# A change to a kernel

A Trainium2 kernel in Tile. Each change is traced through the code before it is run; then its result is given, and at the end why.

## The inputs

From the reference program:

~~~python
D_MODEL = 1024
BATCH = 1
SEQ = 256
DEPTH = 2
MLA_HEADS = 8
MLA_NOPE = 64
MLA_ROPE = 32
MLA_V = 64
MLA_Q_RANK = 256
MLA_KV_RANK = 128
Q_BLOCK = 128
CONV_CH = 512
CONV_WIDTH = 31
RET_HEADS = 4
RET_DK = 128
RET_DV = 256
RET_CHUNK = 128
FFN_HIDDEN = -(-8 * D_MODEL // (3 * 256)) * 256
N_BRANCH = 3
ROPE_BASE = 10000.0
EPS = 1e-6
IN_SPLITS = (MLA_Q_RANK, MLA_KV_RANK, MLA_ROPE, 2 * CONV_CH,
             RET_HEADS * RET_DK, RET_HEADS * RET_DK, RET_HEADS * RET_DV, RET_HEADS * RET_DV,
             N_BRANCH * D_MODEL)
IN_COLS = (MLA_Q_RANK + MLA_KV_RANK + MLA_ROPE + 2 * CONV_CH + 2 * RET_HEADS * RET_DK
           + 2 * RET_HEADS * RET_DV + N_BRANCH * D_MODEL)
kernel_name = "hybrid_mla_conformer_retention_encoder"
~~~

The reference program's inputs, by name, type and shape:

~~~text
x: float32 [1, 256, 1024]
positions: int32 [1, 256]
ln_mix_pre: float32 [2, 1024]
ln_mix_post: float32 [2, 1024]
ln_ffn_pre: float32 [2, 1024]
ln_ffn_post: float32 [2, 1024]
w_in: float32 [2, 1024, 7584]
mla_q_norm: float32 [2, 256]
mla_w_uq: float32 [2, 256, 768]
mla_kv_norm: float32 [2, 128]
mla_w_ukv: float32 [2, 128, 1024]
mla_w_o: float32 [2, 512, 1024]
conv_w_dw: float32 [2, 31, 512]
conv_b_dw: float32 [2, 512]
conv_ln_g: float32 [2, 512]
conv_ln_b: float32 [2, 512]
conv_w_pw: float32 [2, 512, 1024]
ret_decay_logits: float32 [2, 2, 4]
ret_gn_g: float32 [2, 1024]
ret_w_o: float32 [2, 1024, 1024]
w_out: float32 [2, 1024, 1024]
ffn_w_gate: float32 [2, 1024, 2816]
ffn_w_up: float32 [2, 1024, 2816]
ffn_w_down: float32 [2, 2816, 1024]
~~~

## The kernel

This version passes the check below.

~~~python
from contextlib import ExitStack
import concourse.bass as bass
import concourse.tile as tile
from concourse import mybir
from concourse.masks import make_identity
from concourse._compat import with_exitstack
F32 = mybir.dt.float32
F32R = mybir.dt.float32r
BF16 = mybir.dt.bfloat16
I32 = mybir.dt.int32
AF = mybir.ActivationFunctionType
ALU = mybir.AluOpType
AX = mybir.AxisListType
P = 128
D = 1024
SEQ = 256
NB = SEQ // P
DEPTH = 2
KT = D // P
LAG = 5
N_BRANCH = 3
VD = 7
NOPS = 0
TAPS = 1
NHI = 8
NLO = 8
NRAW = 4
WARM = 10
FFN = 2816
FT = FFN // P
EPS = 1e-6
MH, NOPE, ROPE, MV = 8, 64, 32, 64
QK = NOPE + ROPE
QR, KVR = 256, 128
RH, DK, DV = 4, 128, 256
CH, CW = 512, 31
PADW = SEQ + CW - 1
C_A = 0
C_CONV = QR + KVR + ROPE
C_RQ = C_CONV + 2 * CH
C_RK = C_RQ + RH * DK
C_RV = C_RK + RH * DK
C_RG = C_RV + RH * DV
C_GATE = C_RG + RH * DV
INV2PI = 0.15915494309189535
MAGIC = 12582912.0
PI = 3.1415925
TWO_PI_1 = 6.28125
TWO_PI_2 = 0.00193500518798828125
TWO_PI_3 = 3.0199159819567e-07
@with_exitstack
def tile_hybrid_encoder(
    ctx: ExitStack,
    tc: tile.TileContext,
    x: bass.AP,
    positions: bass.AP,
    ln_mix_pre: bass.AP,
    ln_mix_post: bass.AP,
    ln_ffn_pre: bass.AP,
    ln_ffn_post: bass.AP,
    w_in: bass.AP,
    mla_q_norm: bass.AP,
    mla_w_uq: bass.AP,
    mla_kv_norm: bass.AP,
    mla_w_ukv: bass.AP,
    mla_w_o: bass.AP,
    conv_w_dw: bass.AP,
    conv_b_dw: bass.AP,
    conv_ln_g: bass.AP,
    conv_ln_b: bass.AP,
    conv_w_pw: bass.AP,
    ret_decay_logits: bass.AP,
    ret_gn_g: bass.AP,
    ret_w_o: bass.AP,
    w_out: bass.AP,
    ffn_w_gate: bass.AP,
    ffn_w_up: bass.AP,
    ffn_w_down: bass.AP,
    inv_col: bass.AP,
    inv_row: bass.AP,
    rel: bass.AP,
    out: bass.AP,
):
    nc = tc.nc
    V, S, G, T = nc.vector, nc.scalar, nc.gpsimd, nc.tensor
    cst = ctx.enter_context(tc.tile_pool(name="cst", bufs=1))
    wp = ctx.enter_context(tc.tile_pool(name="wp", bufs=8))
    act = ctx.enter_context(tc.tile_pool(name="act", bufs=1))
    sm = ctx.enter_context(tc.tile_pool(name="sm", bufs=5))
    pacc = ctx.enter_context(tc.tile_pool(name="pacc", bufs=4, space=bass.MemoryType.PSUM))
    ptp = ctx.enter_context(tc.tile_pool(name="ptp", bufs=4, space=bass.MemoryType.PSUM))
    def big(name, dt=F32):
        return act.tile([P, 2048], dt, tag="big", name=name, bufs=8)
    def mid(name):
        return act.tile([P, 1024], F32, tag="mid", name=name, bufs=7)
    def half(name):
        return act.tile([P, 512], F32, tag="half", name=name, bufs=7)
    def acc():
        return pacc.tile([P, 512], F32, tag="acc", name="acc")
    def tp():
        return ptp.tile([P, 512], F32, tag="tp", name="tp")
    xs = cst.tile([P, NB, D], F32, tag="xs", name="xs")
    grow1 = mid("grow1")
    nc.sync.dma_start(grow1[0:1, :], ln_mix_pre[0:1, :])
    nc.sync.dma_start(xs[:, 0, :], x[0, 0:P, :])
    ones = cst.tile([1, P], F32, tag="ones", name="ones")
    V.memset(ones, 1.0)
    warm = act.tile([P, 512], BF16, tag="half", name="warm", bufs=7)
    G.memset(warm, 0.0)
    pw = tp()
    gfirst = [acc() for _ in range(2)]
    for i in range(WARM):
        T.matmul(pw, warm[:, :P], warm, start=True, stop=True)
        if i == 3:
            for c in range(2):
                T.matmul(gfirst[c], ones, grow1[0:1, c * 512:(c + 1) * 512], start=True, stop=True)
    ident = cst.tile([P, P], F32, tag="ident", name="ident")
    make_identity(nc, ident)
    nhalf = cst.tile([P, 8], F32, tag="nhalf", name="nhalf")
    G.memset(nhalf, -0.5)
    def rsqrt_eps(out_ap, var_ap):
        G.tensor_scalar(out_ap, var_ap, EPS, None, op0=ALU.add)
        G.tensor_tensor(out_ap, out_ap, nhalf[:, 0:out_ap.shape[-1]], op=ALU.pow)
    def rsqrt_sum(rs, ss):
        G.tensor_scalar(rs, ss[:, 1:2], ss[:, 0:1], EPS, op0=ALU.add, op1=ALU.add)
        G.tensor_tensor(rs, rs, nhalf[:, 0:1], op=ALU.pow)
    vec_steps = []
    pe_steps = []
    def nop():
        pass
    def drain(q, n=None):
        n = len(q) if n is None else min(n, len(q))
        for _ in range(n):
            q.pop(0)()
    def hi_tile():
        return wp.tile([P, 1024], F32R, tag="whi", name="whi", bufs=NHI)
    def lo_tile():
        return wp.tile([P, 1024], F32R, tag="wlo", name="wlo", bufs=NLO)
    def wraw(src, k, c):
        raw = wp.tile([P, 1024], F32, tag="raw", name="raw", bufs=NRAW)
        nc.sync.dma_start(raw[:, :k * c].rearrange("p (k c) -> p k c", k=k),
                          src.rearrange("(k p) c -> p k c", p=P))
        return raw
    def wunit(src, k, c):
        n = k * c
        raw = wraw(src, k, c)[:, :n]
        hi = hi_tile()[:, :n]
        S.copy(hi, raw)
        lo = lo_tile()[:, :n]
        V.tensor_sub(lo, raw, hi.bitcast(F32))
        drain(vec_steps, TAPS)
        return tuple(t.rearrange("p (k c) -> p k c", k=k) for t in (hi, lo))
    def split(hi, lo, src):
        S.copy(hi, src)
        V.tensor_sub(lo, src, hi.bitcast(F32))
    def mm3(o, lh, ll, rh, rl, start, stop):
        T.matmul(o, lh, rh, start=start, stop=False)
        T.matmul(o, lh, rl, start=False, stop=False)
        T.matmul(o, ll, rh, start=False, stop=stop)
    def tok_mm(o, a, b, k0, unit, k, first, last):
        ah, al = a
        wh, wl = unit
        for i in range(k):
            sl = slice(b * P, (b + 1) * P)
            mm3(o, ah[:, k0 + i, sl], al[:, k0 + i, sl], wh[:, i, :], wl[:, i, :],
                first and i == 0, last and i == k - 1)
    def tok_group(w, col, c, a, evac):
        units = [wunit(w[2 * i * P:(2 * i + 2) * P, col:col + c], 2, c) for i in range(4)]
        banks = [acc() for _ in range(NB)]
        for i in range(4):
            for b in range(NB):
                tok_mm(banks[b][:, :c], a, b, 2 * i, units[i], 2, i == 0, i == 3)
            if i == 3:
                for b in range(NB):
                    evac(b, banks[b])
            drain(pe_steps, 1)
    def feat_group(w, col, a, nk, evac):
        ah, al = a
        units = [wunit(w[k0 * P:(k0 + 4) * P, col:col + 256], 4, 256) for k0 in range(0, nk, 4)]
        ps = acc()
        pv = ps.rearrange("p (j n) -> p j n", j=2)
        for j in range(2):
            for k in range(nk):
                wh, wl = units[k // 4]
                js = slice(j * P, (j + 1) * P)
                mm3(pv[:, j, :], wh[:, k % 4, js], wl[:, k % 4, js], ah[:, k, :], al[:, k, :],
                    k == 0, k == nk - 1)
            if j == 1:
                evac(ps)
            if j == 1 or nk == KT:
                drain(pe_steps, 1)
    def gain_tile(src):
        t = mid("gain")
        nc.sync.dma_start(t, src.partition_broadcast(P))
        return t
    def halves():
        return [slice(c * 512, (c + 1) * 512) for c in range(2)]
    def new_hT():
        return tuple(big(n, F32R).rearrange("p (k n) -> p k n", k=KT) for n in ("hTh", "hTl"))
    def pre_norm(b, hn, ss, gain, hT):
        rs = sm.tile([P, 1], F32, tag="rs", name="rs")
        rsqrt_sum(rs, ss)
        for c, cs in enumerate(halves()):
            V.scalar_tensor_tensor(hn[:, cs], xs[:, b, cs], rs, gain[c], op0=ALU.mult, op1=ALU.mult)
        def transposes():
            for c in range(2):
                ps = tp()
                for j in range(4):
                    T.transpose(ps[:, j * P:(j + 1) * P], hn[:, (4 * c + j) * P:(4 * c + j + 1) * P], ident)
                pv = ps.rearrange("p (j n) -> p j n", j=4)
                split(hT[0][:, 4 * c:4 * c + 4, b * P:(b + 1) * P],
                      hT[1][:, 4 * c:4 * c + 4, b * P:(b + 1) * P], pv)
        return transposes
    def first_norm(b, gain, hT):
        hn = mid("hn")
        ss = sm.tile([P, 2], F32, tag="ss2", name="ss2")
        S.activation(hn[:, :512], xs[:, b, :512], AF.Square, scale=1.0 / 32.0, accum_out=ss[:, 0:1])
        V.scalar_tensor_tensor(hn[:, 512:], xs[:, b, 512:], 1.0 / D, xs[:, b, 512:],
                               op0=ALU.mult, op1=ALU.mult, accum_out=ss[:, 1:2])
        pre_norm(b, hn, ss, gain, hT)()
    def boundary(b, banks, gpost, gpre, hT):
        fg = mid("fg")
        ss = sm.tile([P, 2], F32, tag="ss2", name="ss2")
        rs = sm.tile([P, 1], F32, tag="rs", name="rs")
        for c, cs in enumerate(halves()):
            jk = half("junk")
            S.activation(jk, banks[c], AF.Square, scale=1.0 / 32.0, accum_out=ss[:, c:c + 1])
            V.tensor_tensor(fg[:, cs], banks[c], gpost[:, cs], op=ALU.mult)
        rsqrt_sum(rs, ss)
        if hT is not None:
            hn = mid("hn")
            s2 = sm.tile([P, 2], F32, tag="ss2", name="ss2")
        for c, cs in enumerate(halves()):
            V.scalar_tensor_tensor(xs[:, b, cs], fg[:, cs], rs, xs[:, b, cs], op0=ALU.mult, op1=ALU.add)
            if hT is not None:
                S.activation(hn[:, cs], xs[:, b, cs], AF.Square, scale=1.0 / 32.0, accum_out=s2[:, c:c + 1])
            else:
                nc.sync.dma_start(out[0, b * P:(b + 1) * P, cs], xs[:, b, cs])
        return None if hT is None else pre_norm(b, hn, s2, [gpre[:, cs] for cs in halves()], hT)
    HR = ROPE // 2
    NA = SEQ + NB * HR
    cosT = cst.tile([P, NA], F32, tag="cosT", name="cosT")
    sinT = cst.tile([P, NA], F32, tag="sinT", name="sinT")
    cosr = cosT[:, SEQ:].rearrange("p (b n) -> p b n", b=NB)
    sinr = sinT[:, SEQ:].rearrange("p (b n) -> p b n", b=NB)
    cosq = cst.tile([P, NB, HR], F32, tag="cosq", name="cosq")
    sinq = cst.tile([P, NB, HR], F32, tag="sinq", name="sinq")
    lg = cst.tile([P, DEPTH * 2 * RH], F32, tag="lg", name="lg")
    relt = cst.tile([P, 512], F32, tag="relt", name="relt")
    kpad = cst.tile([P, NB, QK], F32, tag="kpad", name="kpad")
    G.memset(kpad, 0.0)
    def setup_tables():
        pos_i = cst.tile([P, NB], I32, tag="posi", name="pos_i")
        nc.sync.dma_start(pos_i, positions.rearrange("o (b p) -> p (o b)", p=P),
                          allow_slow_non_contiguous=True)
        pos_r = act.tile([P, 512], I32, tag="half", name="pos_r", bufs=7)[:, :SEQ]
        nc.sync.dma_start(pos_r, positions[0].partition_broadcast(P))
        inv = half("inv")[:, :HR + 1]
        nc.sync.dma_start(inv[:, :1], inv_col)
        nc.sync.dma_start(inv[:, 1:], inv_row.partition_broadcast(P))
        lgt = half("lgt")
        n = DEPTH * 2 * RH
        xl = lgt[:, 0:n]
        nc.sync.dma_start(xl, ret_decay_logits.rearrange("l t h -> (l t h)").partition_broadcast(P))
        nc.sync.dma_start(relt, rel)
        pos = sm.tile([P, NB], F32, tag="pos", name="pos", bufs=1)
        V.tensor_copy(pos, pos_i)
        av = half("ang")[:, :NA]
        tv = half("tmp")[:, :NA]
        V.tensor_copy(av[:, :SEQ], pos_r)
        V.tensor_scalar(av[:, :SEQ], av[:, :SEQ], inv[:, 0:1], None, op0=ALU.mult)
        for b in range(NB):
            V.tensor_scalar(av[:, SEQ + b * HR:SEQ + (b + 1) * HR], inv[:, 1:], pos[:, b:b + 1], None, op0=ALU.mult)
        for dst, shift, off in ((sinT, 0.0, 0.0), (cosT, 0.25, 1.5707963267948966)):
            V.tensor_scalar(tv, av, INV2PI, shift, op0=ALU.mult, op1=ALU.add)
            V.tensor_scalar(tv, tv, MAGIC, None, op0=ALU.add)
            V.tensor_scalar(tv, tv, MAGIC, None, op0=ALU.subtract)
            V.scalar_tensor_tensor(dst, tv, -TWO_PI_1, av, op0=ALU.mult, op1=ALU.add)
            V.scalar_tensor_tensor(dst, tv, -TWO_PI_2, dst, op0=ALU.mult, op1=ALU.add)
            V.scalar_tensor_tensor(dst, tv, -TWO_PI_3, dst, op0=ALU.mult, op1=ALU.add)
            if off:
                V.tensor_scalar(dst, dst, off, None, op0=ALU.add)
            V.tensor_scalar(dst, dst, PI, -PI, op0=ALU.min, op1=ALU.max)
            S.activation(dst, dst, AF.Sin)
        sc = float(QK) ** -0.5
        V.tensor_scalar(cosq, cosr, sc, None, op0=ALU.mult)
        V.tensor_scalar(sinq, sinr, sc, None, op0=ALU.mult)
        u = lgt[:, 16:32]
        s = lgt[:, 32:48]
        s2 = lgt[:, 48:64]
        q = lgt[:, 64:80]
        V.tensor_scalar(u, xl, -1.0, None, op0=ALU.mult)
        V.tensor_tensor(u, u, xl, op=ALU.min)
        S.activation(u, u, AF.Exp)
        V.tensor_scalar(s, u, 2.0, None, op0=ALU.add)
        V.reciprocal(s, s)
        V.tensor_tensor(s, s, u, op=ALU.mult)
        V.tensor_tensor(s2, s, s, op=ALU.mult)
        V.tensor_scalar(q, s2, 1.0 / 17.0, 1.0 / 15.0, op0=ALU.mult, op1=ALU.add)
        for d in (13.0, 11.0, 9.0, 7.0, 5.0, 3.0, 1.0):
            V.tensor_tensor(q, q, s2, op=ALU.mult)
            V.tensor_scalar(q, q, 1.0 / d, None, op0=ALU.add)
        V.tensor_tensor(q, q, s, op=ALU.mult)
        V.tensor_scalar(xl, xl, 0.0, None, op0=ALU.min)
        V.scalar_tensor_tensor(lg, q, -2.0, xl, op0=ALU.mult, op1=ALU.add)
    def rope(dst, src, c, s, tmp):
        h, n = src.shape[1], src.shape[3]
        V.tensor_tensor(dst, src, c.unsqueeze(1).unsqueeze(1).broadcast_to([P, h, 2, n]), op=ALU.mult)
        sb = s.unsqueeze(1).broadcast_to([P, h, n])
        V.tensor_tensor(tmp[:, :, 0, :], src[:, :, 1, :], sb, op=ALU.mult)
        V.tensor_tensor(tmp[:, :, 1, :], src[:, :, 0, :], sb, op=ALU.mult)
        V.tensor_tensor(dst[:, :, 0, :], dst[:, :, 0, :], tmp[:, :, 0, :], op=ALU.subtract)
        V.tensor_tensor(dst[:, :, 1, :], dst[:, :, 1, :], tmp[:, :, 1, :], op=ALU.add)
    hT = new_hT()
    late = None
    def a_unit(win, i):
        return wunit(win[2 * i * P:(2 * i + 2) * P, C_A:C_CONV], 2, C_CONV)
    first_norm(0, gfirst, hT)
    ua = [a_unit(w_in[0], i) for i in range(2)]
    nc.sync.dma_start(xs[:, 1, :], x[0, P:2 * P, :])
    first_norm(1, gfirst, hT)
    for l in range(DEPTH):
        win = w_in[l]
        if l == 0:
            ua += [a_unit(win, i) for i in range(2, 4)]
        else:
            ua = [a_unit(win, i) for i in range(4)]
        uv = [wunit(win[2 * i * P:(2 * i + 2) * P, C_RV:C_RV + 512], 2, 512) for i in range(4)]
        gqkv = half("gqkv")[:, :QR + KVR]
        nc.sync.dma_start(gqkv[:, :QR], mla_q_norm[l].partition_broadcast(P))
        nc.sync.dma_start(gqkv[:, QR:], mla_kv_norm[l].partition_broadcast(P))
        prow = half("prow")
        nc.sync.dma_start(prow[0:CW, :], conv_w_dw[l])
        nc.sync.dma_start(prow[CW:CW + 1, :], conv_b_dw[l:l + 1, :])
        nc.sync.dma_start(prow[CW + 1:CW + 2, :], conv_ln_g[l:l + 1, :])
        nc.sync.dma_start(prow[CW + 2:CW + 3, :], conv_ln_b[l:l + 1, :])
        grow = act.tile([KT, P], F32, tag="grow", name="grow")
        nc.sync.dma_start(grow, ret_gn_g[l].rearrange("(k p) -> k p", p=P))
        cT = big("cT", F32R)
        cTh, cTl = (cT[:, i * 768:(i + 1) * 768].rearrange("p (k n) -> p k n", k=3) for i in range(2))
        kT = big("kT").rearrange("p (h n) -> p h n", h=MH)
        vrh, vrl = (big(n, F32R).rearrange("p (b n) -> p b n", b=NB) for n in ("vrh", "vrl"))
        rqT = mid("rqT").rearrange("p (h n) -> p h n", h=RH)
        rkT = mid("rkT").rearrange("p (h n) -> p h n", h=RH)
        V4 = "p (h j n) -> p h j n"
        def ret_rope(dstT, g):
            def f(ps):
                pv = ps.rearrange("p (j n) -> p j n", j=2)
                t = half("rt").rearrange("p (j n) -> p j n", j=2)
                d = dstT[:, 2 * g:2 * g + 2, :]
                R = DK // 2
                V.tensor_tensor(d, pv, cosT[:, :SEQ].unsqueeze(1).broadcast_to([P, 2, SEQ]), op=ALU.mult)
                sb = sinT[:, :SEQ].unsqueeze(1).broadcast_to([P, 2, SEQ])
                V.tensor_tensor(t[:R], pv[R:], sb[R:], op=ALU.mult)
                V.tensor_tensor(t[R:], pv[:R], sb[:R], op=ALU.mult)
                V.tensor_tensor(d, d, t, op=ALU.add)
            return f
        def latent(pa, b):
            cn = half("cn")
            ss = sm.tile([P, 2], F32, tag="ss2", name="ss2")
            S.activation(cn[:, :QR], pa[:, :QR], AF.Square, scale=1.0 / 16.0, accum_out=ss[:, 0:1])
            S.activation(cn[:, QR:QR + KVR], pa[:, QR:QR + KVR], AF.Square,
                         scale=float(KVR) ** -0.5, accum_out=ss[:, 1:2])
            rs = sm.tile([P, 2], F32, tag="rs2", name="rs2")
            rsqrt_eps(rs, ss)
            V.scalar_tensor_tensor(cn[:, :QR], pa[:, :QR], rs[:, 0:1], gqkv[:, :QR],
                                   op0=ALU.mult, op1=ALU.mult)
            V.scalar_tensor_tensor(cn[:, QR:QR + KVR], pa[:, QR:QR + KVR], rs[:, 1:2], gqkv[:, QR:],
                                   op0=ALU.mult, op1=ALU.mult)
            tk = sm.tile([P, ROPE], F32, tag="tk", name="tk", bufs=2)
            rope(kpad[:, b, NOPE:].rearrange(V4, h=1, j=2),
                 pa[:, QR + KVR:C_CONV].rearrange(V4, h=1, j=2),
                 cosr[:, b, :], sinr[:, b, :], tk.rearrange(V4, h=1, j=2))
            def f():
                pc = tp()
                for j in range(3):
                    T.transpose(pc[:, j * P:(j + 1) * P], cn[:, j * P:(j + 1) * P], ident)
                T.transpose(pc[:QK, 3 * P:4 * P], kpad[:, b, :], ident)
                S.copy(kT[NOPE:QK, :, b * P:(b + 1) * P],
                       pc[NOPE:QK, 3 * P:4 * P].unsqueeze(1).broadcast_to([ROPE, MH, P]))
                split(cTh[:, :, b * P:(b + 1) * P], cTl[:, :, b * P:(b + 1) * P],
                      pc[:, :3 * P].rearrange("p (j n) -> p j n", j=3))
            return f
        pas = [acc() for _ in range(NB)]
        pvs = [acc() for _ in range(NB)]
        for c, b in ((0, 0), (0, 1), (1, 0), (1, 1)) if l == 0 else ((0, 0), (1, 0), (0, 1), (1, 1)):
            for i in range(4):
                if c == 0:
                    tok_mm(pas[b][:, :C_CONV], hT, b, 2 * i, ua[i], 2, i == 0, i == 3)
                else:
                    tok_mm(pvs[b], hT, b, 2 * i, uv[i], 2, i == 0, i == 3)
                if c == 1 and b == 0 and late is not None and 4 + i == LAG:
                    late()
            if c == 1:
                split(vrh[:, b, :512], vrl[:, b, :512], pvs[b])
        if l == 0:
            setup_tables()
        ccol = act.tile([P, 4, 34], F32, tag="ccol", name="ccol")
        gcol = act.tile([P, KT], F32, tag="gcol", name="gcol")
        def columns():
            pcol = tp()
            for j in range(4):
                T.transpose(pcol[:, j * 34:(j + 1) * 34], prow[0:34, j * P:(j + 1) * P], ident[:34, :34])
            T.transpose(pcol[:, 136:136 + KT], grow, ident[:KT, :KT])
            pcv = pcol[:, :4 * 34].rearrange("p (j n) -> p j n", j=4)
            V.tensor_copy(ccol[:, :, CW:], pcv[:, :, CW:])
            V.tensor_scalar(ccol[:, :, :CW], pcv[:, :, :CW], 0.5, None, op0=ALU.mult)
            V.tensor_copy(gcol, pcol[:, 136:136 + KT])
        pe_steps.append(columns)
        for b in range(NB):
            pe_steps.append(latent(pas[b], b))
        apad = act.tile([P, 4, PADW], F32, tag="apad", name="apad")
        H = CW // 2
        G.memset(apad[:, :, 0:H], 0.0)
        G.memset(apad[:, :, H + SEQ:], 0.0)
        for g in range(2):
            th = half("th")
            feat_group(win, C_CONV + CH + 256 * g, hT, KT,
                       lambda ps: S.activation(th, ps, AF.Tanh, scale=0.5))
            feat_group(win, C_CONV + 256 * g, hT, KT, lambda ps: V.scalar_tensor_tensor(
                apad[:, 2 * g:2 * g + 2, H:H + SEQ], th.rearrange("p (j n) -> p j n", j=2), 1.0,
                ps.rearrange("p (j n) -> p j n", j=2), op0=ALU.add, op1=ALU.mult))
        cacc = mid("cacc").rearrange("p (j n) -> p j n", j=4)
        def tap(j, w):
            def f():
                src = apad[:, j, w:w + SEQ]
                if w == 0:
                    V.tensor_scalar(cacc[:, j, :], src, ccol[:, j, 0:1], ccol[:, j, CW:CW + 1],
                                    op0=ALU.mult, op1=ALU.add)
                else:
                    V.scalar_tensor_tensor(cacc[:, j, :], src, ccol[:, j, w:w + 1], cacc[:, j, :],
                                           op0=ALU.mult, op1=ALU.add)
            return f
        for j in range(4):
            for w in range(CW):
                vec_steps.append(tap(j, w))
        drain(pe_steps)
        qT = big("qT").rearrange("p (h n) -> p h n", h=MH)
        vtok = mid("vtok").rearrange("p (b h d) -> p b h d", b=NB, h=MH)
        QC = MH * QK // 2
        sc = float(QK) ** -0.5
        upe = hi_tile(), lo_tile()
        upv = [t[:, :512].rearrange("p (k h d) -> p k h d", k=2, h=MH) for t in upe]
        un = []
        for c in range(2):
            rv = wraw(mla_w_uq[l][:, c * QC:(c + 1) * QC], 2, QC)[:, :2 * QC].rearrange("p (k h d) -> p k h d", k=2, h=4)
            u = hi_tile(), lo_tile()
            uv = [t[:, :512].rearrange("p (k h d) -> p k h d", k=2, h=4) for t in u]
            for k in range(2):
                split(uv[0][:, k], uv[1][:, k], rv[:, k, :, :NOPE])
                split(upv[0][:, k, 4 * c:4 * c + 4], upv[1][:, k, 4 * c:4 * c + 4], rv[:, k, :, NOPE:])
            un.append([t[:, :512].rearrange("p (k c) -> p k c", k=2) for t in u])
        upe = [t[:, :512].rearrange("p (k c) -> p k c", k=2) for t in upe]
        rv = wraw(mla_w_ukv[l], 1, 1024).rearrange("p (h t d) -> p t h d", h=MH, t=2)
        u = hi_tile(), lo_tile()
        uv = [t.rearrange("p (t h d) -> p t h d", t=2, h=MH) for t in u]
        for t in range(2):
            split(uv[0][:, t], uv[1][:, t], rv[:, t])
        uk, uw = ([t[:, i * 512:(i + 1) * 512].rearrange("p (k c) -> p k c", k=1) for t in u] for i in range(2))
        def up_T(dst, u, ug, a, k0, nk, scale):
            def f():
                pq = acc()
                for j in range(2):
                    for k in range(nk):
                        js = slice(ug * 256 + j * P, ug * 256 + (j + 1) * P)
                        mm3(pq[:, j * SEQ:(j + 1) * SEQ], u[0][:, k, js], u[1][:, k, js],
                            a[0][:, k0 + k, :], a[1][:, k0 + k, :], k == 0, k == nk - 1)
                pv = pq.rearrange("p (j n) -> p j n", j=2)
                for i in range(2):
                    S.activation(dst[:NOPE, i::2, :], pv[i * NOPE:(i + 1) * NOPE], AF.Copy, scale=scale)
            return f
        qpe = half("qpe").rearrange("p (b c) -> p b c", b=NB)
        pq = acc()
        for b in range(NB):
            tok_mm(pq[:, b * 256:(b + 1) * 256], (cTh, cTl), b, 0, upe, 2, True, True)
        for b in range(NB):
            tq = half("tq")[:, :256]
            V5 = "p (h j n) -> p h j n"
            rope(qpe[:, b].rearrange(V5, h=MH, j=2), pq[:, b * 256:(b + 1) * 256].rearrange(V5, h=MH, j=2),
                 cosq[:, b, :], sinq[:, b, :], tq.rearrange(V5, h=MH, j=2))
        for c in range(2):
            up_T(qT[:, 4 * c:4 * c + 4, :], un[c], 0, (cTh, cTl), 0, 2, sc)()
        for c in range(2):
            up_T(kT[:, 4 * c:4 * c + 4, :], uk, c, (cTh, cTl), 2, 1, 1.0)()
        for b in range(NB):
            pk = acc()
            tok_mm(pk, (cTh, cTl), b, 2, uw, 1, True, True)
            S.copy(vtok[:, b].rearrange("p h d -> p (h d)"), pk)
        def qpe_T():
            pt = tp()
            for g in range(2):
                for b in range(NB):
                    T.transpose(pt[:, g * SEQ + b * P:g * SEQ + (b + 1) * P], qpe[:, b, g * P:(g + 1) * P], ident)
            pv = pt.rearrange("p (g n) -> p g n", g=2)
            for i in range(4):
                S.copy(qT[NOPE:QK, i::4, :], pv[i * ROPE:(i + 1) * ROPE])
        pe_steps.append(qpe_T)
        for g in range(2):
            feat_group(win, C_RQ + g * 256, hT, KT, ret_rope(rqT, g))
        for g in range(2):
            feat_group(win, C_RK + g * 256, hT, KT, ret_rope(rkT, g))
        oTr = big("oTr", F32R)
        oTh = oTr[:, :1024].rearrange("p (k n) -> p k n", k=4)
        oTl = oTr[:, 1024:].rearrange("p (k n) -> p k n", k=4)
        NPR = MH // 2
        pTs, pes = {}, {}
        def mla_b(pr):
            def f():
                for b in range(NB):
                    ps = tp()
                    for j in range(2):
                        T.matmul(ps[:, j * SEQ:(j + 1) * SEQ], qT[:QK, 2 * pr + j, b * P:(b + 1) * P],
                                 kT[:QK, 2 * pr + j, :], start=True, stop=True)
                    nm = sm.tile([P, 2], F32, tag="nm", name="nm")
                    V.reduce_max(nm, ps.rearrange("p (j n) -> p j n", j=2), axis=AX.X, negate=True)
                    pe = half("pe")
                    sme = sm.tile([P, 2], F32, tag="sme", name="sme")
                    for j in range(2):
                        js = slice(j * SEQ, (j + 1) * SEQ)
                        S.activation(pe[:, js], ps[:, js], AF.Exp, bias=nm[:, j:j + 1],
                                     accum_out=sme[:, j:j + 1])
                    V.reciprocal(sme, sme)
                    for j in range(2):
                        js = slice(j * SEQ, (j + 1) * SEQ)
                        S.activation(pe[:, js], pe[:, js], AF.Copy, scale=sme[:, j:j + 1])
                    pes[pr, b] = pe
            return f
        def mla_c(pr):
            def f():
                pT = mid("pT").rearrange("p (h k n) -> p h k n", h=2, k=2)
                pTs[pr] = pT
                for b in range(NB):
                    pe = pes.pop((pr, b))
                    pt = tp()
                    for jk in range(4):
                        T.transpose(pt[:, jk * P:(jk + 1) * P], pe[:, jk * P:(jk + 1) * P], ident)
                    S.copy(pT[:, :, :, b * P:(b + 1) * P],
                           pt.rearrange("p (h k n) -> p h k n", h=2, k=2))
            return f
        def mla_d(pr):
            def f():
                pT = pTs.pop(pr)
                po = tp()
                for k in range(NB):
                    for j in range(2):
                        T.matmul(po[64 * j:64 * j + 64, :SEQ], vtok[:, k, 2 * pr + j, :], pT[:, j, k, :],
                                 start=(k == 0), stop=(k == NB - 1))
                split(oTh[:, pr, :], oTl[:, pr, :], po[:, :SEQ])
            return f
        for t in range(NPR + 2):
            for d, stage in ((0, mla_b), (1, mla_c), (2, mla_d)):
                if 0 <= t - d < NPR:
                    pe_steps.append(stage(t - d))
        gs = big("gs").rearrange("p (b n) -> p b n", b=NB)
        tok_group(win, C_RV + 512, 512, hT, lambda b, ps: split(vrh[:, b, 512:], vrl[:, b, 512:], ps))
        for c, cs in enumerate(halves()):
            tok_group(win, C_RG + c * 512, 512, hT, lambda b, ps: S.activation(gs[:, b, cs], ps, AF.Silu))
        drain(pe_steps)
        onT = []
        sTs, ons = {}, {}
        def ret_a(h):
            def f():
                dec = half("dec")
                hf, hb = l * 2 * RH + h, (l * 2 + 1) * RH + h
                S.activation(dec[:, 0:256], relt[:, 0:256], AF.Exp, scale=lg[:, hb:hb + 1])
                S.activation(dec[:, 256:512], relt[:, 256:512], AF.Exp, scale=lg[:, hf:hf + 1])
                V.tensor_tensor(dec[:, P:2 * P], dec[:, P:2 * P], dec[:, 2 * P:3 * P], op=ALU.mult)
                ps = tp()
                for k in range(NB):
                    T.matmul(ps[:, k * SEQ:(k + 1) * SEQ], rkT[:, h, k * P:(k + 1) * P], rqT[:, h, :],
                             start=True, stop=True)
                sT = half("sT")
                dv = dec.rearrange("p (i n) -> p i n", i=4)
                for k in range(NB):
                    ks = slice(k * SEQ, (k + 1) * SEQ)
                    V.scalar_tensor_tensor(sT[:, ks].rearrange("p (i n) -> p i n", i=2),
                                           ps[:, ks].rearrange("p (i n) -> p i n", i=2),
                                           float(DK) ** -0.5, dv[:, 1::2, :] if k == 0 else dv[:, 0:2, :],
                                           op0=ALU.mult, op1=ALU.mult)
                sh = act.tile([P, 512], F32R, tag="half", name="sTh", bufs=7)
                sl = act.tile([P, 512], F32R, tag="half", name="sTl", bufs=7)
                split(sh, sl, sT)
                sTs[h] = sh, sl
            return f
        def ret_b(h):
            def f():
                sh, sl = sTs.pop(h)
                po = tp()
                for b in range(NB):
                    for k in range(NB):
                        ks = slice(k * SEQ + b * P, k * SEQ + (b + 1) * P)
                        hs = slice(h * DV, (h + 1) * DV)
                        mm3(po[:, b * DV:(b + 1) * DV], sh[:, ks], sl[:, ks], vrh[:, k, hs], vrl[:, k, hs],
                            k == 0, k == NB - 1)
                st = sm.tile([P, NB, 6], F32, tag="st", name="st")
                mv = sm.tile([P, NB, 2], F32, tag="mv", name="mv")
                for b in range(NB):
                    V.bn_stats(st[:, b, :], po[:, b * DV:(b + 1) * DV])
                    V.bn_aggr(mv[:, b, :], st[:, b, :])
                rs = sm.tile([P, 2], F32, tag="rs2", name="rs2")
                rsqrt_eps(rs, mv[:, :, 1])
                on = half("on")
                for b in range(NB):
                    bs = slice(b * DV, (b + 1) * DV)
                    V.scalar_tensor_tensor(on[:, bs], po[:, bs], mv[:, b, 0:1], gs[:, b, h * DV:(h + 1) * DV],
                                           op0=ALU.subtract, op1=ALU.mult)
                    S.activation(on[:, bs], on[:, bs], AF.Copy, scale=rs[:, b:b + 1])
                ons[h] = on
            return f
        def ret_c(h):
            def f():
                if not onT:
                    onT.extend(big(n, F32R).rearrange("p (k n) -> p k n", k=KT) for n in ("onTh", "onTl"))
                on = ons.pop(h)
                pt = tp()
                for j in range(2):
                    for b in range(NB):
                        T.transpose(pt[:, j * SEQ + b * P:j * SEQ + (b + 1) * P],
                                    on[:, b * DV + j * P:b * DV + (j + 1) * P], ident)
                for j in range(2):
                    k = 2 * h + j
                    js = slice(j * SEQ, (j + 1) * SEQ)
                    S.activation(onT[0][:, k, :], pt[:, js], AF.Copy, scale=gcol[:, k:k + 1])
                    V.scalar_tensor_tensor(onT[1][:, k, :], pt[:, js], gcol[:, k:k + 1],
                                           onT[0][:, k, :].bitcast(F32), op0=ALU.mult, op1=ALU.subtract)
            return f
        for t in range(RH + 3):
            for d, stage in ((0, ret_a), (1, ret_b), (3, ret_c)):
                if 0 <= t - d < RH:
                    if d == 3 and t - d == RH - 1:
                        pe_steps.extend([nop] * NOPS)
                    pe_steps.append(stage(t - d))
        sT2 = []
        zb = []
        def conv_a(b):
            def f():
                pt = tp()
                for j in range(4):
                    T.transpose(pt[:, j * P:(j + 1) * P], cacc[:, j, b * P:(b + 1) * P], ident)
                st = sm.tile([P, 6], F32, tag="st1", name="st1")
                mv = sm.tile([P, 2], F32, tag="mv1", name="mv1")
                V.bn_stats(st, pt)
                V.bn_aggr(mv, st)
                rs = sm.tile([P, 1], F32, tag="rs", name="rs")
                rsqrt_eps(rs, mv[:, 1:2])
                z = half("z")
                V.tensor_scalar(z, pt, mv[:, 0:1], rs, op0=ALU.subtract, op1=ALU.mult)
                zb.append(z)
            return f
        def conv_b(g):
            def f():
                if not sT2:
                    sr = big("sr", F32R)
                    sT2.extend(sr[:, i * 1024:(i + 1) * 1024].rearrange("p (k n) -> p k n", k=4) for i in range(2))
                pt = tp()
                for j in range(2):
                    for b in range(NB):
                        T.transpose(pt[:, j * SEQ + b * P:j * SEQ + (b + 1) * P],
                                    zb[b][:, (2 * g + j) * P:(2 * g + j + 1) * P], ident)
                sf = half("sf")
                for j in range(2):
                    js = slice(j * SEQ, (j + 1) * SEQ)
                    S.activation(sf[:, js], pt[:, js], AF.Silu, scale=ccol[:, 2 * g + j, CW + 1:CW + 2],
                                 bias=ccol[:, 2 * g + j, CW + 2:CW + 3])
                split(sT2[0][:, 2 * g:2 * g + 2, :], sT2[1][:, 2 * g:2 * g + 2, :],
                      sf.rearrange("p (j n) -> p j n", j=2))
            return f
        m = big("m")
        mT = []
        branches = ((0, mla_w_o[l], (oTh, oTl), 4), (2, ret_w_o[l], onT, 8), (1, conv_w_pw[l], sT2, 4))
        items = [(n, g) for n in range(N_BRANCH) for g in range(4)]
        ths = {}
        def gate(n, g):
            ths[n, g] = half("th")
            feat_group(win, C_GATE + branches[n][0] * D + g * 256, hT, KT,
                       lambda ps: S.activation(ths[n, g], ps, AF.Tanh, scale=0.5))
        def merge(n, g):
            def f(ps):
                th = ths.pop((n, g))
                mg = m[:, g * 512:(g + 1) * 512]
                if n == 0:
                    V.scalar_tensor_tensor(mg, th, 1.0, ps, op0=ALU.add, op1=ALU.mult)
                    return
                V.scalar_tensor_tensor(th, th, 1.0, ps, op0=ALU.add, op1=ALU.mult)
                V.tensor_add(mg, mg, th)
                if n == 2:
                    if not mT:
                        mT.extend(big(nm, F32R).rearrange("p (k n) -> p k n", k=KT) for nm in ("mTh", "mTl"))
                    hi, lo = (t[:, 2 * g:2 * g + 2, :].rearrange("p k n -> p (k n)") for t in mT)
                    S.activation(hi, mg, AF.Copy, scale=0.5)
                    V.scalar_tensor_tensor(lo, mg, 0.5, hi.bitcast(F32), op0=ALU.mult, op1=ALU.subtract)
            return f
        for i in range(len(items) + 1):
            if i == VD:
                drain(vec_steps)
                pe_steps.extend([conv_a(0), conv_a(1), nop, nop, conv_b(0), conv_b(1)])
            if i < len(items):
                gate(*items[i])
            if i > 0:
                n, g = items[i - 1]
                if n and g == 0:
                    drain(pe_steps)
                br, w, a, nk = branches[n]
                feat_group(w, g * 256, a, nk, merge(n, g))
        gpost, gpre = gain_tile(ln_mix_post[l]), gain_tile(ln_ffn_pre[l])
        uo = [[wunit(w_out[l][2 * i * P:(2 * i + 2) * P, cs], 2, 512) for i in range(4)] for cs in halves()]
        hT = new_hT()
        late = None
        for b in range(NB):
            banks = []
            for c in range(2):
                pw = acc()
                for i in range(4):
                    tok_mm(pw, mT, b, 2 * i, uo[c][i], 2, i == 0, i == 3)
                    if late is not None and 4 * c + i == LAG:
                        late()
                banks.append(pw)
            late = boundary(b, banks, gpost, gpre, hT)
        hid = [(big(f"hidh{i}", F32R).rearrange("p (k n) -> p k n", k=8),
                big(f"hidl{i}", F32R).rearrange("p (k n) -> p k n", k=8)) for i in range(3)]
        ug, uu = [[wunit(w[l][2 * i * P:(2 * i + 2) * P, 0:512], 2, 512) for i in range(4)]
                  for w in (ffn_w_gate, ffn_w_up)]
        def hid_t(sg, b):
            def f():
                pt = tp()
                for j in range(4):
                    T.transpose(pt[:, j * P:(j + 1) * P], sg[:, j * P:(j + 1) * P], ident)
                split(hid[0][0][:, 0:4, b * P:(b + 1) * P], hid[0][1][:, 0:4, b * P:(b + 1) * P],
                      pt.rearrange("p (j n) -> p j n", j=4))
            return f
        for b in range(NB):
            pg = acc()
            for i in range(4):
                tok_mm(pg, hT, b, 2 * i, ug[i], 2, i == 0, i == 3)
            sg = half("sg")
            S.activation(sg, pg, AF.Silu)
            pu = acc()
            for i in range(4):
                tok_mm(pu, hT, b, 2 * i, uu[i], 2, i == 0, i == 3)
                if b == 0 and 4 + i == LAG:
                    late()
            V.tensor_tensor(sg, sg, pu, op=ALU.mult)
            pe_steps.append(hid_t(sg, b))
        for g in range(2, FT // 2):
            sg = half("sg")
            feat_group(ffn_w_gate[l], g * 256, hT, KT, lambda ps: S.activation(sg, ps, AF.Silu))
            def up(ps):
                V.tensor_tensor(sg, sg, ps, op=ALU.mult)
                hh, hl = hid[g // 4]
                k0 = (2 * g) % 8
                split(hh[:, k0:k0 + 2, :], hl[:, k0:k0 + 2, :], sg.rearrange("p (j n) -> p j n", j=2))
            feat_group(ffn_w_up[l], g * 256, hT, KT, up)
        drain(pe_steps)
        LAST = 4
        NP = FT // 2
        banks = [[acc() for _ in range(2)] for _ in range(NB)]
        def down_unit(i, cs):
            return wunit(ffn_w_down[l][2 * i * P:(2 * i + 2) * P, cs], 2, 512)
        for i in range(NP - LAST):
            for c, cs in enumerate(halves()):
                u = down_unit(i, cs)
                for b in range(NB):
                    tok_mm(banks[b][c], hid[i // 4], b, (2 * i) % 8, u, 2, i == 0, False)
        gpost = gain_tile(ln_ffn_post[l])
        ud = [[down_unit(i, cs) for i in range(NP - LAST, NP)] for cs in halves()]
        hT = None
        if l < DEPTH - 1:
            hT = new_hT()
            gpre = gain_tile(ln_mix_pre[l + 1])
        for b in range(NB):
            for c in range(2):
                for i in range(NP - LAST, NP):
                    tok_mm(banks[b][c], hid[i // 4], b, (2 * i) % 8, ud[c][i - NP + LAST], 2, False, i == NP - 1)
                    if b == 1 and hT is not None and LAST * c + i - NP + LAST == LAG:
                        late()
            late = boundary(b, banks[b], gpost, gpre, hT)
_INS = ["x", "positions", "ln_mix_pre", "ln_mix_post", "ln_ffn_pre", "ln_ffn_post", "w_in",
        "mla_q_norm", "mla_w_uq", "mla_kv_norm", "mla_w_ukv", "mla_w_o",
        "conv_w_dw", "conv_b_dw", "conv_ln_g", "conv_ln_b", "conv_w_pw",
        "ret_decay_logits", "ret_gn_g", "ret_w_o", "w_out",
        "ffn_w_gate", "ffn_w_up", "ffn_w_down"]
_OUTS = [((1, SEQ, D), "float32")]
def _constants():
    import numpy as np
    f = np.float32
    def inv(dim):
        return np.power(f(10000.0), -(np.arange(0, dim, 2, dtype=f) / f(dim)), dtype=f)
    r = np.arange(P, dtype=f)[None, :] - np.arange(P, dtype=f)[:, None]
    dist = np.concatenate([P - r, np.maximum(-r, 0), np.maximum(r, 0), P + r], axis=1)
    i = inv(DK)
    return {"inv_col": np.concatenate([i, -i])[:, None], "inv_row": inv(ROPE), "rel": dist.astype(f)}
def kernel(**inputs):
    import numpy as _np
    import concourse.bacc as _bacc
    import concourse.tile as _tile
    from concourse import mybir as _mybir
    from concourse.bass_utils import run_bass_kernel_spmd as _run
    nc = _bacc.Bacc("TRN2", target_bir_lowering=False, num_devices=1)
    arrays, args = {}, []
    named = [(name, inputs[name]) for name in _INS] + list(_constants().items())
    for name, a in named:
        a = _np.ascontiguousarray(a)
        arrays[f"in_{name}_dram"] = a
        args.append(nc.dram_tensor(f"in_{name}_dram", a.shape, _mybir.dt.from_np(a.dtype), kind="ExternalInput").ap())
    for i, (shape, dtype) in enumerate(_OUTS):
        dt = _mybir.dt.from_np(_np.dtype(dtype))
        args.append(nc.dram_tensor(f"out_{i}_dram", shape, dt, kind="ExternalOutput").ap())
    with _tile.TileContext(nc) as tc:
        tile_hybrid_encoder(tc, *args)
    r = _run(nc, [arrays], core_ids=[0])
    got = tuple(r.results[0][f"out_{i}_dram"] for i in range(len(_OUTS)))
    return got[0]
~~~

## The check

Each version is built for the chip and then run in the instruction-level simulator with its race detector on. The run must end, and the outputs must be finite and agree with the reference within bounds. A version can fail by a data race, a semaphore race, a deadlock, NaN or inf, wrong values, a read of memory that it has not written, or a refusal by the build. The simulator fills memory that was never written with NaN and refuses most reads of bytes that still belong to an earlier tile. Tile gives a tile its slot at its first write; tiles of one tag take their slots in the order in which the code first writes them, while other ready work may be reordered; a deadlock over slots is found when the kernel is built.

## Change 1, to the kernel above

~~~diff
--- before.py
+++ after.py
@@ -92,7 +92,7 @@
     def big(name, dt=F32):
         return act.tile([P, 2048], dt, tag="big", name=name, bufs=8)
     def mid(name):
-        return act.tile([P, 1024], F32, tag="mid", name=name, bufs=7)
+        return act.tile([P, 1024], F32, tag="mid", name=name, bufs=4)
     def half(name):
         return act.tile([P, 512], F32, tag="half", name=name, bufs=7)
     def acc():
~~~

### Trace

1. The diff has one hunk: `mid(name)` goes from `bufs=7` to `bufs=4` on tag "mid" in pool `act`, [128,1024] F32, 4096 bytes per partition per slot. SBUF use falls by 12288 bytes. The shared tag covers `grow1`, `hn`, `gain`, `fg`, `rqT`, `rkT`, `cacc`, `vtok` and `pT`. Shapes, PSUM banks and indices stay as they were.

2. Space: the pool only shrinks, so no space refusal arises.

3. Start of the kernel. `grow1` is written by DMA and last read by the two `gfirst` matmuls at `i == 3`. The gains that `first_norm` uses are the PSUM banks `gfirst`, not a mid tile. `hn` for b=0 and `hn` for b=1 are each last read by their own transposes, issued immediately through `pre_norm(...)()`. That is three tiles for four slots, all of which drain without a later mid tile.

4. Order of first writes in layer 0 after that. `rqT` and `rkT` are named early, but a name takes no slot; the first write does. `cacc` is first written by `tap(0, 0)`. The taps enter `vec_steps` after the conv `feat_group` calls, and only `wunit` drains them. The uq and ukv loads use `wraw`, so no tap is drained there. `vtok` is written by `S.copy(vtok[:, b]..., pk)` before the C_RQ groups. Then the first `wunit` of C_RQ g=0 emits `tap(0, 0)`, which writes `cacc`. The evac of C_RQ g=0 writes `rqT`, and that of C_RK g=0 writes `rkT`. Order: vtok, cacc, rqT, rkT. Four tiles fill four slots.

5. Could a `pT` come earlier? The mla stages are appended to `pe_steps` only after both C_RK groups, so `pT(0)` is the fifth tile. Its first write is `S.copy(pT[:, :, :, b * P:(b + 1) * P], ...)` in `mla_c(0)`.

6. Which of the four is released before that write?
   - `vtok`: read by `T.matmul(po[...], vtok[:, k, 2 * pr + j, :], pT[:, j, k, :])` in `mla_d(0)` to `mla_d(3)`. Each of those reads a pT, so its release comes after `pT(0)`.
   - `rqT`, `rkT`: last read by `ret_a(3)`, appended after `drain(pe_steps)` that follows the C_RG groups.
   - `cacc`: 124 taps, then `conv_a(0)` and `conv_a(1)`, appended at i == VD = 7 in the branch loop.

7. Can reordering rescue it by running `ret_a` for all heads ahead of `pT(0)`? `ret_a` writes `ps = tp()`. Tiles of tag "tp" are first written in code order, and `mla_d(0)` has `po = tp()`, whose first write is a matmul reading `pT(0)`. That `po` stands ahead of every `ret_a` ps and every `conv_a` pt. So `ret_a` waits on `po`, `po` waits on `pT(0)`, and `pT(0)` waits on a slot held by `rqT`, `rkT`, `vtok` or `cacc`. `conv_a` closes the same ring for `cacc`. The cycle holds whichever slot is offered.

8. How far short is the count? At t=2 the stages run `mla_b(2)`, `mla_c(1)`, `mla_d(0)`. `mla_c(1)` writes `pT(1)` while `pT(0)` is still to be read by `mla_d(0)`, so six are live: vtok, cacc, rqT, rkT, pT(0), pT(1). Seven slots cover this; four miss by two.

9. Remaining places. In the merge boundary, `gpost`, `gpre`, `fg` and `hn` make four, and the second block's `fg` reuses the slot of the first once its two xs updates finish. Its `hn` has a slot at the latest once the first `hn` is released by `late()`, called at 4c+i == 5 inside the b=1 matmuls, ahead of that write. That place closes by itself and comes later than step 7 anyway.

10. Races, stale reads and values: the tile framework orders slot reuse by releases, so too few slots give waiting instead of overwriting. No new name, operand or moved read exists.

11. Weighing: the cycle at `pT(0)` in layer 0 involves only data dependencies and in-order first writes, so it is certain on any schedule. The forecast is a deadlock over slots of tag "mid", found when the kernel is built.

Verdict before the run: it deadlocks (chance of passing: 2 in 100).

### Result

The version deadlocked.

~~~text
DeadlockException: Deadlock detected!
Tile pT_1218 (needed by I-1224, InstTensorCopy from kernel.py::537) is waiting for a slot of tag 'mid' of pool 'act' (bufs=4); all of that tag's slots are held by cacc_700, rkT_223, rqT_222, vtok_702.
Tile acc_1538 (needed by I-1539, InstMatmult from kernel.py::157) is waiting for a slot of tag 'acc' (without tag= or offset=, a tile's tag is its name) of pool 'pacc' (bufs=4); all of that tag's slots are held by acc_1299, acc_1300, acc_1436, acc_1437.
Tile whi_1935 (needed by I-1936, InstTensorCopy from kernel.py::148) is waiting for a slot of tag 'whi' (without tag= or offset=, a tile's tag is its name) of pool 'wp' (bufs=8); all of that tag's slots are held by whi_1526, whi_1533, whi_1619, whi_1626, whi_1724, whi_1785, whi_1792, whi_1890.
Tile raw_2083 (needed by I-2084, InstDMACopy from kernel.py::141) is waiting for a slot of tag 'raw' (without tag= or offset=, a tile's tag is its name) of pool 'wp' (bufs=4); all of that tag's slots are held by raw_1933, raw_1940, raw_2033, raw_2076.
If the tiles on a line above must be live at the same time, raise bufs= for their tag or give some of them another tag.
  line 808, in kernel: with _tile.TileContext(nc) as tc:
~~~

## Why change 1 failed

Another version passed the same check. Against the failing version:

~~~diff
--- before.py
+++ after.py
@@ -21,10 +21,10 @@
 N_BRANCH = 3
 VD = 7
 NOPS = 0
-TAPS = 1
-NHI = 8
+TAPS = 2
+NHI = 9
 NLO = 8
-NRAW = 4
+NRAW = 5
 WARM = 10
 FFN = 2816
 FT = FFN // P
@@ -92,7 +92,7 @@
     def big(name, dt=F32):
         return act.tile([P, 2048], dt, tag="big", name=name, bufs=8)
     def mid(name):
-        return act.tile([P, 1024], F32, tag="mid", name=name, bufs=4)
+        return act.tile([P, 1024], F32, tag="mid", name=name, bufs=5)
     def half(name):
         return act.tile([P, 512], F32, tag="half", name=name, bufs=7)
     def acc():
~~~

The message says `pT_1218` waits for a slot of tag 'mid' with bufs=4, and all four are held by `cacc_700`, `rkT_223`, `rqT_222` and `vtok_702`.

None can be given up before the first `pT` is written. `vtok` is last read in `mla_d`, beside a `pT`. `rqT` and `rkT` are last read in `ret_a(3)`. `cacc` is last read by the `conv_a` transposes. The first matmul of `mla_d(0)` reads `pT[:, j, k, :]` and is also the first write of `po = tp()`. Tiles of one tag are first written in code order, so the `ps = tp()` of every `ret_a` and the `pt = tp()` of every `conv_a` stand behind that `po`. `pT` waits for readers that wait for `pT`. That rule comes from the check's description; the holders come from the message. The 'acc', 'whi' and 'raw' lines are likely knock-on stalls.

The cure is `bufs=5` in `mid`. Four long-lived tiles plus one `pT` fit. The next `pT` waits, but `po` of `mla_d(0)` does not depend on it: of four 'tp' slots only the two `pt` of `mla_c(1)` stay held, so `mla_d(0)` can read the first `pT` and free its slot. This removes the cycle and does not merely silence the report. The `TAPS`, `NHI` and `NRAW` edits do not shorten any of the four lifetimes.

On a chip. The build stops while the instructions are being ordered, so no program exists and nothing reaches a chip.

The trace in hindsight. The forecast was right. Steps 4 to 7 decided it: they name the four holders that the message prints and close the ring through `po` and the 'tp' order.

Step 8 is false. It says "six are live" and "four miss by two". Code order puts `mla_c(1)` before `mla_d(0)`, but `mla_d(0)` needs nothing from `pT(1)`, and its `po` finds a 'tp' slot. Five tiles must be live together, so four miss by one; the version with `bufs=5` passed. Step 4 also says that only `wunit` drains the taps. `drain(vec_steps)` at `i == VD` drains the rest, but only in the branch loop, so the order of first writes in step 4 stands.

The result settles which four tiles hold the slots, and that the build stops at a `pT` copy. Step 9's later boundary count with four slots is not run.

To carry over. When a shared tag's `bufs` is cut, list the tiles whose last reader comes after the next first write, follow the in-order first writes of other tags such as 'tp' to see whether that reader can run early, and count only tiles that truly depend on each other, not all that code order makes overlap.
